# A change to a kernel

A Trainium2 kernel in raw Bass. Each change is traced through the code before it is run; then its result is given, and at the end why.

## The inputs

From the reference program:

~~~python
D_MODEL = 1024
BATCH = 1
SEQ = 512
DEPTH = 2
N_META = 16
HG_HEADS = 8
HG_KDIM = 128
HG_VDIM = 128
HG_WIDTH = HG_HEADS * HG_VDIM
HG_QK_WIDTH = HG_HEADS * HG_KDIM
CHUNK = 16
AT_HEADS = 8
AT_HEAD_DIM = 64
AT_WIDTH = AT_HEADS * 2 * AT_HEAD_DIM
MIX_WIDTH = HG_WIDTH + AT_WIDTH
Q_BLOCK = 128
ROPE_THETA = 10000.0
NORM_EPS = 1e-6
F_FLOOR = 1e-30
IN_COLS = (HG_QK_WIDTH, HG_QK_WIDTH, HG_QK_WIDTH, HG_WIDTH, HG_WIDTH,
           AT_WIDTH, AT_WIDTH, AT_WIDTH, AT_WIDTH)
IN_WIDTH = 9216
kernel_name = "hymba_hgrn2_diffattn_encoder"
_drawn_inputs = setup_inputs
def setup_inputs(seed: int = 0) -> dict:
    key = jax.random.key(seed)
    ks = jax.random.split(key, 10)
    f32 = jnp.float32
    return {
        "x": jax.random.normal(ks[0], (BATCH, SEQ, D_MODEL), f32),
        "meta_tokens": jax.random.normal(ks[1], (N_META, D_MODEL), f32),
        "norm_g": 1.0 + 0.02 * jax.random.normal(ks[2], (DEPTH, D_MODEL), f32),
        "w_in": jax.random.normal(ks[3], (DEPTH, D_MODEL, IN_WIDTH), f32) * D_MODEL ** -0.5,
        "hg_lb_logits": jax.random.normal(ks[4], (DEPTH, 2, HG_QK_WIDTH), f32),
        "hg_norm_g": 1.0 + 0.02 * jax.random.normal(ks[5], (DEPTH, HG_VDIM), f32),
        "diff_lambda": 0.1 * jax.random.normal(ks[6], (DEPTH, 4, AT_HEAD_DIM), f32),
        "diff_subln_g": 1.0 + 0.02 * jax.random.normal(ks[7], (DEPTH, 2 * AT_HEAD_DIM), f32),
        "w_out": jax.random.normal(ks[8], (DEPTH, MIX_WIDTH, D_MODEL), f32) * MIX_WIDTH ** -0.5,
        "final_norm_g": 1.0 + 0.02 * jax.random.normal(ks[9], (D_MODEL,), f32),
    }
def setup_inputs(seed=0):
    import zlib
    import numpy as np
    out = dict(_drawn_inputs(seed))
    spreads = {}
    factors = {'hg_norm_g': 4.737, 'diff_subln_g': 6.23, 'final_norm_g': 2.855}
    for name, (base, spread) in spreads.items():
        noise = np.random.default_rng([zlib.crc32(name.encode()), seed]).standard_normal(out[name].shape)
        drawn = base * np.exp(spread * noise) if base else spread * noise
        out[name] = jnp.asarray(drawn.astype(out[name].dtype))
    for name, factor in factors.items():
        out[name] = (out[name] * factor).astype(out[name].dtype)
    return out
~~~

## The kernel

This version passes the check below. Parts that the changes do not touch are left out, as marked.

~~~python
import math
from contextlib import ExitStack
import concourse.bass as bass
import numpy as np
from concourse import mybir
P = 128
DEPTH = 2
D_MODEL = 1024
N_META = 16
SEQ = 512
T = N_META + SEQ
HALF = T // 2
HG_HEADS = 8
AT_HEADS = 8
AT_HEAD_DIM = 64
HEADS = HG_HEADS + AT_HEADS
KT = D_MODEL // P
IN_TILES = 9216 // P
OUT_TILES = D_MODEL // P
NORM_EPS = 1e-6
F_FLOOR = 1e-30
ROPE_THETA = 10000.0
N_CHUNKS = SEQ // P
LEVELS = 8
META_LEVELS = 5
HG_TILES = ("zf", "zb", "q", "v", "g")
AT_TILES = ("aq", "ak", "av", "ag")
LAST = DEPTH - 1
REAL_ONLY = ("q", "g", "aq", "ag", "outA", "outB", "outC")
STAGE_USE = {"zf": 0, "zb": 1, "g": 2, "aq": 0, "ak": 1, "ag": 2}
TOTALS_AT = {}
_at = 0
for _m in (2, 4, 8, 16, 32, 64, 128):
    TOTALS_AT[_m] = _at
    _at += T // _m
TOTALS = _at
EARLY_TILES = 4
EARLY_K = KT - 1
def layer_units():
    units = []
    for c in range(HEADS):
        units += [(what, c, i, c - 1) for i, what in enumerate(HG_TILES if c < HG_HEADS else AT_TILES)]
        if c == HG_HEADS + 1:
            units += [("outA", c, j, c - 1) for j in range(OUT_TILES)]
    units += [("outB", HEADS, j, HEADS - 1) for j in range(EARLY_TILES)]
    units += [("outB", HEADS, j, HEADS) for j in range(EARLY_TILES, EARLY_TILES + 2)]
    units += [("outC", HEADS, 0, HEADS)]
    return units + [("outB", HEADS, j, HEADS) for j in range(EARLY_TILES + 2, OUT_TILES)]
UNITS = layer_units()
LAYER_UNITS = len(UNITS)
FIRST_UNIT = {c: next(i for i, u in enumerate(UNITS) if u[1] == c and u[0] != "outA") for c in range(HEADS)}
OUT_A_END = max(i for i, u in enumerate(UNITS) if u[0] == "outA") + 1
OUT_B = UNITS.index(("outB", HEADS, 0, HEADS - 1))
OUT_LATE = OUT_B + EARLY_TILES
OUT_C = OUT_LATE + 2
TILE_ORDER = (EARLY_TILES, EARLY_TILES + 1, *range(EARLY_TILES), *range(EARLY_TILES + 2, OUT_TILES))
TURN_KEYS = LEVELS + 1
HG_STEPS = LEVELS + 5
KF, KB, QB, QF = range(4)
TURNS = LEVELS - 1
READY = LEVELS + 1
AT_STEPS = 2 * 6 + 1
HG_FEED = (2, 3, 3, 3, 3, 3, 4, 4, 3, 3, 3, 4, 2)
AT_FEED = (3, 3, 3, 2, 2, 3, 2, 3, 2, 3, 2, 2, 2)
LAST_FEED = (2, 2, 1, 1, 3, 3, 3, 3, 2, 3, 2, 2, 1)
STACK_AFTER = {FIRST_UNIT[c] + (12 if c == HG_HEADS + 1 else 6): c - HG_HEADS for c in range(HG_HEADS, HEADS)}
def steps_of(c):
    return HG_STEPS if c < HG_HEADS else AT_STEPS
def mix_step(c):
    return HG_STEPS - 2 if c < HG_HEADS else 3
def stack_step(c):
    return HG_STEPS - 2 if c < HG_HEADS else 2 * 5 - 1
def share_fed(c, s):
    shares = HG_FEED if c < HG_HEADS else AT_FEED if c < HEADS - 1 else LAST_FEED
    return sum(shares[:s + 1]) / sum(shares)
def fed_units(c):
    fed = [i for i, u in enumerate(UNITS) if u[3] == c]
    return fed[0], fed[-1] + 1
def pieces_per_unit(c):
    return EARLY_K if c == HEADS - 1 else KT
def pieces_by(c, s):
    if s < 0:
        return 0
    first, last = fed_units(c)
    pieces = (last - first) * pieces_per_unit(c)
    return round(share_fed(c, s) * pieces)
def units_after(c, s):
    first, _ = fed_units(c)
    n = pieces_per_unit(c)
    return range(first + pieces_by(c, s - 2) // n, first + pieces_by(c, s - 1) // n)
def unit_of(tile):
    return next(i for i, u in enumerate(UNITS) if u[0] == "outB" and u[2] == tile)
def short(l, what):
    return l == LAST and what in REAL_ONLY
def query_chunks(l):
    return N_CHUNKS + (l < LAST)
def before(a, full, per):
    return full * min(a, LAST * per) + (full - 1) * max(a - LAST * per, 0)
def turned(n):
    return before(n, 2, HEADS)
def units_left(c):
    return units_after(c, steps_of(c)) if c >= 0 else ()
def units_followed(c, s):
    if c == HG_HEADS - 1:
        first = fed_units(c)[0]
        units = {TURN_KEYS: [first], TURN_KEYS + 1: [first + 1, first + 2]}.get(s, [])
    elif not HG_HEADS < c < HEADS - 1:
        units = [*units_after(c, s)]
    elif s % 2 == 1:
        units = [*units_after(c, s - 2), *units_after(c, s - 1)]
    else:
        units = []
    if s == 1 and c > 0:
        units = [*units_not_followed(c - 1), *units]
    return units
def units_not_followed(c):
    end = steps_of(c)
    late = [i for t in (end - 2, end - 1) for i in units_after(c, t)] if HG_HEADS < c < HEADS - 1 else []
    return [*late, *units_left(c)]
def encoder_trunk(nc, x_t, w_units, norm_g, lb_logits, hg_gain, lambdas, at_gain, final_g,
                  level_masks, identity, rope, out_t):
    f32 = mybir.dt.float32
    f32r = mybir.dt.float32r
    i32 = mybir.dt.int32
    ALU = mybir.AluOpType
    ACT = mybir.ActivationFunctionType
    X = mybir.AxisListType.X
    N_RAW = 2
    N_CUT = 3
    ctx = ExitStack()
    with ctx:
        def sb(name, shape, dt=f32):
            return ctx.enter_context(nc.sbuf_tensor(name, shape, dt))
        def sem(name):
            return ctx.enter_context(nc.semaphore(name))
        h = sb("h", [P, KT, T])
        u_hi = sb("u_hi", [P, KT, T], f32r)
        u_lo = sb("u_lo", [P, KT, T], f32r)
        mix_hi = sb("mix_hi", [P, 8, T], f32r)
        mix_lo = sb("mix_lo", [P, 8, T], f32r)
        w_raw = sb("w_raw", [P, N_RAW, KT, P])
        w_hi = sb("w_hi", [P, N_CUT, KT, P], f32r)
        w_lo = sb("w_lo", [P, N_CUT, KT, P], f32r)
        masks = sb("masks", [P, LEVELS - 1, P], i32)
        ident = sb("ident", [P, P])
        ones = sb("ones", [P, P])
        cos_sin = sb("cos_sin", [P, 2, T])
        g_in = sb("g_in", [P, DEPTH, KT])
        g_final = sb("g_final", [P, KT])
        g_hg = sb("g_hg", [P, DEPTH])
        g_at = sb("g_at", [P, DEPTH])
        lb = sb("lb", [P, DEPTH, 2 * HG_HEADS])
        one_minus_lb = sb("one_minus_lb", [P, DEPTH, 2 * HG_HEADS])
        lb_work = sb("lb_work", [P, 4, 2 * HG_HEADS])
        lam_sum = sb("lam_sum", [P, DEPTH, 2])
        lam = sb("lam", [P, DEPTH])
        stage = sb("stage", [P, 2, 2, T])
# ... lines 158 to 190 left out
        proj = [ctx.enter_context(nc.psum_tensor(f"proj{i}", [P, 2, 512], f32)) for i in range(2)]
        pair = ctx.enter_context(nc.psum_tensor("pair", [P, 2, 512], f32))
        main = ctx.enter_context(nc.psum_tensor("main", [P, 512], f32))
        meta = ctx.enter_context(nc.psum_tensor("meta", [P, 512], f32))
# ... lines 195 to 201 left out
        hi_cut = sem("hi_cut")
        lo_cut = sem("lo_cut")
        unit_done = sem("unit_done")
# ... lines 205 to 258 left out
        def chunk(c):
            return slice(N_META + c * P, N_META + (c + 1) * P)
        def evac_count(t):
            return t // 2 + 1
        def last_out(l, j):
            return pair if j % 2 == 0 else proj[(l * LAYER_UNITS + OUT_C) % 2]
        def squares(j):
            return slice((j % N_CHUNKS) * P, (j % N_CHUNKS + 1) * P)
        def two(ap):
            return ap.rearrange("p (h n) -> p h n", h=2)
        def block_half(x, m, half):
            first = 0 if m < N_META else N_META
            return x[:, :, first:T].rearrange("p a (b h m) -> p a b h m", h=2, m=m)[:, :, :, half, :]
        def block_totals(a, m, half):
            n = (T if m <= N_META else SEQ) // m
            skip = 1 if m == N_META else 0
            src = gate_f[:, a, 0:T] if m == 1 else \
                totals[:, a, TOTALS_AT[m] + skip:TOTALS_AT[m] + n]
            return src.rearrange("p a (b h) -> p a b h", h=2)[:, :, :, half]
        def grown(l, what, bank):
            return bank[:, 0, 0:SEQ] if short(l, what) else bank[:, :, both]
        def rows_of(l, what, x):
            return x[:, N_META:T] if short(l, what) else two(x)
        def tokens(l, what):
            return slice(N_META if short(l, what) else 0, T)
        def normed(n):
            return slice(N_META if n == DEPTH else 0, T)
        def normed_halves(n):
            return ((0, slice(0, SEQ), normed(n)),) if n == DEPTH else \
                tuple((b, both, keys) for b, keys in enumerate(halves))
        def u_out(k):
            if k < 4:
                return decay[:, k, N_META:T]
            return ops[:, 0, k - 4, N_META:T]
        def halves_of(c, first, m, cols_at, n):
            at = ops[:, c % 2, first, cols_at:cols_at + n]
            return bass.AP(tensor=at.tensor, offset=at.offset,
                           ap=[[8 * T, P], [2 * m, n // (2 * m)], [T + m, 2], [1, m]])
        def moved_halves(c, first, m):
            at = 0 if m < N_META else N_META
            whole = halves_of(c, first, m, at, T - at)
            part, blocks, half, one = whole.ap
            return bass.AP(tensor=whole.tensor, offset=whole.offset, ap=[part, half, blocks, one])
        def facing_totals(m, first):
            at = gate_f[:, :, 0:T] if m == 1 else totals[:, :, TOTALS_AT[m]:TOTALS]
            skip = 1 if m == N_META else 0
            n_pairs = (T if m < N_META else SEQ) // (2 * m)
            across = at.ap[1][0]
            start, stride = (skip + 1, across - 1) if first == KF else (across + skip + 1, -across - 1)
            return bass.AP(tensor=at.tensor, offset=at.offset + start,
                           ap=[at.ap[0], [stride, 2], [2, n_pairs], [0, m]])
# ... lines 310 to 312 left out
            def stack_other(a):
                sp.wait_ge(stack_hi, 4 * (a + 1))
                for comp, rows in enumerate(comps):
                    sp.dma_start(k_stack[comps[1 - comp], comp, :].bitcast(f32),
                                 k_stack[rows, comp, :].bitcast(f32)).then_inc(stacked, 16)
                sp.wait_ge(stack_lo, 4 * a + 2)
                for comp, rows in enumerate(comps):
                    sp.dma_start(q_stack[comps[1 - comp], comp, :].bitcast(f32), gate_f[rows, 2, :])\
                        .then_inc(stacked, 16)
# ... lines 322 to 341 left out
        def _(pool):
# ... lines 343 to 351 left out
            def cut_low(u):
                pool.wait_ge(hi_cut, u + 1)
                pool.tensor_tensor(w_lo[:, u % N_CUT, :, :], w_raw[:, u % N_RAW, :, :],
                                   w_hi[:, u % N_CUT, :, :].bitcast(f32), ALU.subtract)\
                    .then_inc(lo_cut, 1)
            def invert_rms(n):
                pool.wait_ge(sq_ready, n + 1)
                if n > 0:
                    pool.wait_ge(o_scaled, n)
                pool.tensor_scalar(o_inv[:, :], o_sums[:, :], P * NORM_EPS, None, ALU.add)\
                    .then_inc(pool_step, 1)
                pool.wait_ge(pool_step, n + 1)
                pool.tensor_tensor(o_inv[:, :], o_inv[:, :], minus_half[:, :], ALU.pow)\
                    .then_inc(o_inv_ready, 1)
            def cut_mixed(n):
                pool.wait_ge(mix_hi_ready, n + 1)
                ts = tokens(n // HEADS, "outA")
                pool.tensor_tensor(mix_lo[:, n % 8, ts], mixed_t[:, ts],
                                   mix_hi[:, n % 8, ts].bitcast(f32), ALU.subtract)\
                    .then_inc(mix_lo_ready, 1)
            for u in range(N_CUT):
                cut_low(u)
            for l in range(DEPTH):
                base = l * LAYER_UNITS
                def follow(units):
                    for i in units:
                        if base + i + N_CUT < DEPTH * LAYER_UNITS:
                            cut_low(base + i + N_CUT)
                follow(range(len(HG_TILES)))
                for c in range(HEADS):
                    n = l * HEADS + c
                    for s in range(steps_of(c)):
                        if s == mix_step(c) and c > 0:
                            cut_mixed(n - 1)
                        follow(units_after(c, s))
                    invert_rms(n)
                    follow(units_left(c))
                cut_mixed(l * HEADS + HEADS - 1)
                follow(range(OUT_LATE, LAYER_UNITS))
        @block.scalar
        def _(act):
            own = [0]
            first_squares = [0]
            def step(ins):
                own[0] += 1
                ins.then_inc(act_step, 1)
                return own[0]
            def cut_high(u):
                act.wait_ge(raw_in[u % N_RAW], 16 * (u // N_RAW + 1))
                if u >= N_CUT:
                    act.wait_ge(unit_done, u - N_CUT + 1)
                act.activation(w_hi[:, u % N_CUT, :, :], w_raw[:, u % N_RAW, :, :], ACT.Copy)\
                    .then_inc(hi_cut, 1)
# ... lines 405 to 418 left out
            def root(n):
                act.wait_ge(h_sq_summed, n + 1)
                if n == DEPTH:
                    act.activation(sq[:, normed(n)], pair[:, 0, 0:SEQ], ACT.Sqrt, bias=eps_count[:, :])\
                        .then_inc(root_ready, 1)
                else:
                    act.activation(two(sq[:, :]), pair[:, :, both], ACT.Sqrt, bias=eps_count[:, :])\
                        .then_inc(root_ready, 1)
            def load_root_table():
                step(act.activation(warm[:, :], eps_count[:, :], ACT.Sqrt))
            def cut_u(l):
                for k in range(KT):
                    act.wait_ge(u_ready, l * KT + k + 1)
                    act.activation(u_hi[:, k, :], qk_dec[:, (k % 4) // 2, k % 2, :], ACT.Copy)\
                        .then_inc(u_hi_ready, 1)
            def evacuate(l, i):
                what, c, j, _ = UNITS[i]
                t = l * LAYER_UNITS + i
                src = grown(l, what, proj[t % 2])
                act.wait_ge(unit_done, t + 1)
                if what not in ("outA", "outB", "outC"):
                    use = (l * HEADS + c) * 3 + STAGE_USE.get(what, 0)
                    if what in HG_TILES and l * HG_HEADS + c > 0:
                        act.wait_ge(k_scaled, 2 * (l * HG_HEADS + c))
                    if what not in ("q", "v", "av") and use >= 2:
                        act.wait_ge(stage_read, use - 1)
                    a, b = (rows_of(l, what, stage[:, use % 2, x, :]) for x in range(2))
                    done = evacuated[t % 2]
                    if what in ("zf", "zb"):
                        d = 0 if what == "zf" else 1
                        row = d * HG_HEADS + c
                        if t == 0:
                            act.wait_ge(bounds_ready, 1)
                        step(act.activation(a, src, ACT.Sigmoid))
                        act.activation(b, src, ACT.Sigmoid, scale=-1.0).then_inc(done, 1)
                        act.wait_ge(done, evac_count(t))
                        act.activation(ops[:, c % 2, (KF, KB)[d], :], stage[:, use % 2, 1, :], ACT.Copy,
                                       scale=one_minus_lb[:, l, row:row + 1]).then_inc(k_scaled, 1)
                    elif what == "q":
                        g = l * HG_HEADS + c
                        if g > 0:
                            act.wait_ge(level_done, (g - 1) * LEVELS + 1)
                            act.wait_ge(qk_ready, (g - 1) * READY + 2)
                        act.activation(rows_of(l, what, q_raw), src, ACT.Copy).then_inc(done, 1)
                    elif what in ("v", "av"):
                        act.activation(two(v_t[:, :]), src, ACT.Copy).then_inc(done, 1)
                    elif what in ("g", "ag"):
                        if what == "g":
                            step(act.activation(a, src, ACT.Sigmoid))
                        else:
                            step(act.activation(a, src, ACT.Tanh, scale=0.5))
                        act.activation(b, src, ACT.Copy).then_inc(done, 1)
                    else:
                        act.activation(a, src, ACT.Copy,
                                       scale=AT_HEAD_DIM ** -0.5 if what == "aq" else 1.0)\
                            .then_inc(done, 1)
                if t + N_CUT < DEPTH * LAYER_UNITS:
                    cut_high(t + N_CUT)
            def copy_v(n):
                act.wait_ge(v_turned, n + 1)
                step(act.activation(v_main[:, :, :], main[:, :].rearrange("p (c n) -> p c n", c=4), ACT.Copy))
                act.activation(v_meta[0:N_META, :], meta[0:N_META, 0:P], ACT.Copy).then_inc(v_ready, 1)
            def scale_output(n):
                act.wait_ge(o_inv_ready, n + 1)
                chunks = query_chunks(n // HEADS)
                for j in range(chunks):
                    rows = P if j < N_CHUNKS else N_META
                    ins = act.activation(o_rows[0:rows, j, :], o_rows[0:rows, j, :], ACT.Copy,
                                         scale=o_inv[0:rows, j:j + 1])
                    if j < chunks - 1:
                        step(ins)
                    else:
                        ins.then_inc(o_scaled, 1)
            def copy_diagonal(g):
                act.wait_ge(level_done, g * LEVELS + 1)
                act.activation(score[:, :, :], pair[:, 0, :].rearrange("p (c n) -> p c n", c=N_CHUNKS),
                               ACT.Copy).then_inc(level_read, 1)
            def copy_keys(g, c, lv):
# ... lines 497 to 502 left out
                m = 2 ** (lv - 1)
                first = 0 if m < N_META else N_META
                dst = k_level[:, lv % 2, first:T].rearrange("p (b h m) -> p b h m", h=2, m=m)
                act.activation(dst, halves_of(c, KF, m, first, T - first), ACT.Copy).then_inc(k_copied, 1)
            def hgrn(l, c, s):
                n, g = l * HEADS + c, l * HG_HEADS + c
# ... lines 509 to 512 left out
                if 2 <= s <= TURNS:
                    copy_keys(g, c, s)
                if s == 2 and c > 0:
                    scale_output(n - 1)
                if s == TURN_KEYS:
                    copy_v(n)
                    act.wait_ge(k_turned, 2 * g + 1)
                    act.activation(cols[:, 0:4, :], pair[:, 0, :].rearrange("p (c n) -> p c n", c=4),
                                   ACT.Copy).then_inc(k_ready, 1)
                if s == TURN_KEYS + 1:
                    act.wait_ge(k_turned, 2 * g + 2)
                    step(act.activation(cols[:, 4:7, :],
# ... lines 525 to 547 left out
            def attend(l, c, s):
# ... lines 549 to 551 left out
                if i < chunks:
                    rows = P if i < 4 else N_META
                    if comp == 0 and i >= 2:
                        act.wait_ge(p_ready, chunks_before + i - 1)
                    act.wait_ge(max_ready, 2 * chunks_before + 2 * i + comp + 1)
# ... lines 557 to 559 left out
                if s == 1:
                    copy_v(n)
                if comp == 0 and 2 <= i < 2 + chunks:
                    j = i - 2
                    rows = P if j < 4 else N_META
# ... lines 565 to 581 left out
                    if j == 0:
                        first_squares[0] = own[0]
                if comp == 1 and 1 <= i < 1 + chunks:
                    j = i - 1
                    rows = P if j < 4 else N_META
                    act.wait_ge(p_turned, chunks_before + j + 1)
                    step(act.activation(cols[:, 0:4, 0:rows],
                                        main[:, :].rearrange("p (c n) -> p c n", c=4)[:, :, 0:rows],
                                        ACT.Copy))
                    act.activation(cols[0:N_META, 4, 0:rows], meta[0:N_META, 0:rows], ACT.Copy)\
                        .then_inc(pt_ready, 1)
            def stack_high(l, c):
                a = l * AT_HEADS + c - HG_HEADS
                act.wait_ge(stage_read, 3 * (l * HEADS + c) + 2)
                for i, stack in enumerate((q_stack, k_stack)):
                    for comp, rows in enumerate(comps):
                        act.activation(stack[rows, comp, :], gate_f[rows, i, :], ACT.Copy)\
                            .then_inc(stack_hi, 1)
            def round_mixed(l, c):
                n = l * HEADS + c
                if c >= HG_HEADS:
                    act.wait_ge(unit_done, l * LAYER_UNITS + OUT_A_END)
                act.wait_ge(mixed, n + 1)
                ts = tokens(l, "outA")
                act.activation(mix_hi[:, c % 8, ts], mixed_t[:, ts], ACT.Copy).then_inc(mix_hi_ready, 1)
            act.wait_ge(ones_set, 4)
            act.wait_ge(pads_set, 5)
            load_root_table()
            for k in range(KT):
                square_h(0, k)
            cut_high(0)
            root(0)
            for u in range(1, N_CUT):
                cut_high(u)
            for l in range(DEPTH):
                cut_u(l)
                if l == 0:
                    act.wait_ge(lb_max, 1)
                    act.activation(lb_work[:, 0:2, :], lb_work[:, 0:2, :], ACT.Exp).then_inc(lb_exp, 1)
                    act.wait_ge(lb_max, 2)
                    act.activation(lam_sum[:, :, :], lam_sum[:, :, :], ACT.Exp).then_inc(lb_exp, 1)
                for i in range(len(HG_TILES)):
                    evacuate(l, i)
                for c in range(HEADS):
                    for s in range(steps_of(c)):
                        (hgrn if c < HG_HEADS else attend)(l, c, s)
                        if s == stack_step(c) and HG_HEADS <= c + 1 < HEADS:
                            stack_high(l, c + 1)
                        if s == mix_step(c) and c > 0:
                            round_mixed(l, c - 1)
                        for i in [*(units_left(c - 1) if s == 0 else ()), *units_after(c, s)]:
                            evacuate(l, i)
                for i in units_left(HEADS - 1):
                    evacuate(l, i)
                round_mixed(l, HEADS - 1)
                act.wait_ge(act_step, own[0])
                load_root_table()
                k = 0
                for i in range(OUT_LATE, LAYER_UNITS):
                    if i < OUT_C:
                        evacuate(l, i)
                    for _ in range(EARLY_TILES if i == OUT_C else 1):
                        square_h(l + 1, k)
                        k += 1
                    if i >= OUT_C:
                        evacuate(l, i)
                root(l + 1)
        @block.vector
        def _(dve):
            own = [0]
            def step(ins):
                own[0] += 1
                ins.then_inc(dve_step, 1)
                return own[0]
            def after(w):
                dve.wait_ge(dve_step, w)
            def prepare_lower_bounds():
                dve.wait_ge(consts_in, 16 * 8)
                w = step(dve.tensor_tensor(lb_work[:, 2, :], lb[:, 0, :], lb[:, 1, :], ALU.max))
                after(w)
                step(dve.tensor_tensor(lb_work[:, 0, :], lb[:, 0, :], lb_work[:, 2, :], ALU.subtract))
                dve.tensor_tensor(lb_work[:, 1, :], lb[:, 1, :], lb_work[:, 2, :], ALU.subtract)\
                    .then_inc(lb_max, 1)
                w = step(dve.tensor_tensor(lam_prod[:, :, :], lam_in[:, :, 0, :], lam_in[:, :, 1, :],
                                           ALU.mult))
                after(w)
                dve.tensor_reduce(lam_sum[:, :, :].rearrange("p a b -> p (a b)"), lam_prod[:, :, :],
                                  axis=X, op=ALU.add).then_inc(lb_max, 1)
                dve.wait_ge(lb_exp, 1)
                w = step(dve.tensor_tensor(lb_work[:, 2, :], lb_work[:, 0, :], lb_work[:, 1, :], ALU.add))
                after(w)
                w = step(dve.reciprocal(lb_work[:, 3, :], lb_work[:, 2, :]))
                after(w)
                step(dve.tensor_tensor(lb_work[:, 0, :], lb_work[:, 0, :], lb_work[:, 3, :], ALU.mult))
                w = step(dve.tensor_tensor(lb_work[:, 1, :], lb_work[:, 1, :], lb_work[:, 3, :], ALU.mult))
                after(w)
                w = step(dve.tensor_tensor(lb_work[:, 2, :], lb_work[:, 0, :], lb_work[:, 1, :], ALU.add))
                after(w)
# ... lines 680 to 686 left out
                for l in range(DEPTH):
# ... lines 688 to 692 left out
                    step(dve.tensor_scalar(g_at[:, l:l + 1], g_at[:, l:l + 1],
                                           math.sqrt(P) * (1.0 - init) * 0.5, None, ALU.mult))
                step(dve.tensor_scalar(g_hg[:, :], g_hg[:, :], math.sqrt(P), None, ALU.mult))
                w = step(dve.tensor_scalar(g_final[:, :], g_final[:, :], math.sqrt(D_MODEL), None, ALU.mult))
                after(w)
            def add_squares(n, k):
                dve.wait_ge(h_sq, n * KT + k + 1)
                if k > 1:
                    dve.wait_ge(h_sq_added, n * (KT - 2) + k - 1)
                ts = normed(n)
                dve.tensor_tensor(sq[:, ts], decay[:, 0, ts] if k == 1 else sq[:, ts], decay[:, k % 4, ts],
                                  ALU.add).then_inc(h_sq_added, 1)
            def invert_roots(n):
                dve.wait_ge(root_ready, n + 1)
                after(step(dve.reciprocal(sq[:, normed(n)], sq[:, normed(n)])))
# ... lines 708 to 722 left out
            def norm_out():
                invert_roots(DEPTH)
                for k in range(KT):
                    dve.scalar_tensor_tensor(u_out(k), h[:, k, N_META:T], g_final[:, k:k + 1],
                                             sq[:, N_META:T], ALU.mult, ALU.mult).then_inc(out_ready, 1)
            def follow(l, i):
                what, c, j, _ = UNITS[i]
                t = l * LAYER_UNITS + i
                n = l * HEADS + c
# ... lines 732 to 739 left out
                if what == "outC":
                    for tile in range(EARLY_TILES):
                        first = l * LAYER_UNITS + unit_of(tile)
                        dve.wait_ge(evacuated[first % 2], evac_count(first))
                        if tile < EARLY_TILES - 1:
                            dve.wait_ge(last_done, l * (EARLY_TILES - 1) + tile + 1)
# ... lines 746 to 758 left out
                if what in ("zf", "zb"):
# ... lines 760 to 763 left out
                    after(w)
                    dve.tensor_scalar(gate_f[:, d, :], a, F_FLOOR, None, ALU.max)\
                        .then_inc(stage_read, 1)
                elif what == "g":
# ... lines 768 to 781 left out
            def stack_low(a):
                for i, stack in enumerate((q_stack, k_stack)):
                    for comp, rows in enumerate(comps):
                        dve.wait_ge(stack_hi, 4 * a + 2 * i + comp + 1)
                        low = gate_f[rows, 2, :] if i == 0 else k_low[rows, comp, :]
                        dve.tensor_tensor(low, gate_f[rows, i, :], stack[rows, comp, :].bitcast(f32),
                                           ALU.subtract).then_inc(stack_lo, 1)
            def copy_level(g, lv):
                dve.wait_ge(level_done, g * LEVELS + lv + 1)
                src = pair[:, lv % 2, :].rearrange("p (c n) -> p c n", c=N_CHUNKS)
                dve.wait_ge(level_read, g * LEVELS + lv)
                mask = masks[:, lv - 1, :].unsqueeze(1).to_broadcast([P, N_CHUNKS, P])
                dve.copy_predicated(score[:, :, :], mask, src).then_inc(level_read, 1)
# ... lines 795 to 806 left out
            def total_pairs(lv):
                m = 2 ** (lv - 1)
                first = 0 if m < N_META else N_META
                n_pairs = (T - first) // (2 * m)
                out_at = TOTALS_AT[2 * m]
                if lv > 1:
                    after(made["totals"])
                made["totals"] = step(dve.tensor_tensor(
                    totals[:, :, out_at:out_at + n_pairs],
                    block_totals(slice(0, 2), m, 0), block_totals(slice(0, 2), m, 1), ALU.mult))
# ... lines 817 to 837 left out
            def widen_queries(g, c, lv):
                m = 2 ** (lv - 1)
                dve.wait_ge(qk_ready, g * READY + lv + 1)
                dve.wait_ge(level_done, g * LEVELS + lv + 1)
                queries = moved_halves(c, QB, m)
                dve.tensor_tensor(queries, queries, facing_totals(m, QB), ALU.mult).then_inc(qk_ready, 1)
# ... lines 844 to 867 left out
            def scale_output(n):
                dve.wait_ge(o_inv_ready, n + 1)
                rows = o_rows[:, 0:N_CHUNKS, :]
                ins = dve.tensor_tensor(rows, rows, o_inv[:, 0:N_CHUNKS].unsqueeze(2)
                                        .to_broadcast([P, N_CHUNKS, P]), ALU.mult)
                if n // HEADS < LAST:
                    step(ins)
                    rows = o_rows[0:N_META, N_CHUNKS, :]
                    ins = dve.tensor_scalar(rows, rows, o_inv[0:N_META, N_CHUNKS:N_CHUNKS + 1], None, ALU.mult)
                ins.then_inc(o_scaled, 1)
            def gate_main(l, c):
                n = l * HEADS + c
                gain = g_hg[:, l:l + 1] if c < HG_HEADS else g_at[:, l:l + 1]
                dve.wait_ge(o_turned, turned(n) + 1)
                dve.wait_ge(stage_read, 3 * n + 3)
                if n > 0:
                    dve.wait_ge(mix_lo_ready, n)
                ins = dve.scalar_tensor_tensor(mixed_t[:, N_META:T], main[:, :], gain,
                                               gates[:, c % 2, N_META:T], ALU.mult, ALU.mult)
                if l < LAST:
                    step(ins)
                else:
                    ins.then_inc(mixed, 1)
            def gate_meta(l, c):
                if l == LAST:
                    return
                gain = g_hg[:, l:l + 1] if c < HG_HEADS else g_at[:, l:l + 1]
                dve.wait_ge(o_turned, turned(l * HEADS + c) + 2)
                dve.scalar_tensor_tensor(mixed_t[:, 0:N_META], meta[:, 0:N_META], gain,
                                         gates[:, c % 2, 0:N_META], ALU.mult, ALU.mult).then_inc(mixed, 1)
            def hgrn(l, c, s):
                n, g = l * HEADS + c, l * HG_HEADS + c
                if s == 0:
                    start_operands(l, c)
                elif s == 1:
                    widen_keys(g, c, 1)
                    total_pairs(1)
                elif s <= LEVELS:
                    lv = s - 1
                    widen_queries(g, c, lv)
                    if lv < TURNS:
                        widen_keys(g, c, lv + 1)
                    copy_level(g, lv)
                    if lv < TURNS:
                        total_pairs(lv + 1)
                    if lv == META_LEVELS - 1 and l < LAST:
                        copy_meta_levels(g)
                elif s == TURN_KEYS:
                    if c > 0:
                        gate_main(l, c - 1)
                elif s == TURN_KEYS + 1:
                    chain_back(g)
                elif s == TURN_KEYS + 2:
                    chain_forward(g)
                    if c > 0:
                        gate_meta(l, c - 1)
            def row_max(a, i, comp):
                rows = P if i < 4 else N_META
                dve.wait_ge(s_done, 2 * before(a, 5, AT_HEADS) + 2 * i + comp + 1)
                dve.tensor_reduce(neg_max[0:rows, i % 2, comp:comp + 1], pair[0:rows, :, both],
                                  axis=mybir.AxisListType.XY, op=ALU.max, negate=True)\
                    .then_inc(max_ready, 1)
            def attend(l, c, s):
                a = l * AT_HEADS + c - HG_HEADS
                i, comp = s // 2, s % 2
                chunks, chunks_before = query_chunks(l), before(a, 5, AT_HEADS)
                if i < chunks:
                    row_max(a, i, comp)
                if s == 1:
                    scale_output(l * HEADS + c - 1)
                elif s == 2:
                    gate_main(l, c - 1)
                    gate_meta(l, c - 1)
                if comp == 0 and 1 <= i < 1 + chunks:
                    j = i - 1
                    r = slice(0, P if j < 4 else N_META)
                    dve.wait_ge(exp_done, 2 * chunks_before + 2 * j + 2)
                    w = step(dve.reciprocal(row_inv[r, j % 2, :], row_sum[r, j % 2, :]))
                    after(w)
                    w = step(dve.scalar_tensor_tensor(row_inv[r, j % 2, 1:2], row_inv[r, j % 2, 1:2],
                                                      lam[r, l:l + 1], row_sum[r, j % 2, 0:1],
                                                      ALU.mult, ALU.mult))
                    if j >= 2:
                        dve.wait_ge(p_turned, chunks_before + j - 1)
                    after(w)
                    e0, e1 = decay[r, 2 * (j % 2), :], decay[r, 2 * (j % 2) + 1, :]
                    dve.scalar_tensor_tensor(qk_dec[r, j % 2, 0, :], e1, row_inv[r, j % 2, 1:2], e0,
                                             ALU.mult, ALU.add).then_inc(p_ready, 1)
            for k in range(1, KT - 1):
                add_squares(0, k)
            dve.wait_ge(gain_in, 16)
            for k in range(KT):
                dve.wait_ge(x_in[k], 16)
            after(step(dve.tensor_scalar(g_in[:, :, :], g_in[:, :, :], math.sqrt(D_MODEL), None, ALU.mult)))
            for l in range(DEPTH):
                norm_u(l)
                if l == 0:
                    prepare_lower_bounds()
                for i in range(len(HG_TILES) - 1):
                    follow(l, i)
                for c in range(HEADS):
                    for s in range(steps_of(c)):
                        (hgrn if c < HG_HEADS else attend)(l, c, s)
                        if c == 0 and s == 1:
                            follow(l, len(HG_TILES) - 1)
                        if s == stack_step(c) + 1 and HG_HEADS <= c + 1 < HEADS:
                            stack_low(l * AT_HEADS + c + 1 - HG_HEADS)
                        for i in units_followed(c, s):
                            follow(l, i)
                scale_output(l * HEADS + HEADS - 1)
                for i in units_not_followed(HEADS - 1):
                    follow(l, i)
                gate_main(l, HEADS - 1)
                gate_meta(l, HEADS - 1)
                for i in range(OUT_LATE, LAYER_UNITS):
                    follow(l, i)
                    if i > OUT_C:
                        add_squares(l + 1, TILE_ORDER.index(UNITS[i][2]) - 1)
            norm_out()
        @block.tensor
        def _(pe):
            def piece(l, i, k):
                what, c, j, _ = UNITS[i]
                t = l * LAYER_UNITS + i
                if k == 0:
                    pe.wait_ge(lo_cut, t + 1)
                    if t >= 2:
                        pe.wait_ge(evacuated[t % 2], evac_count(t - 2))
                    if what == "outA":
                        pe.wait_ge(mix_lo_ready, l * HEADS + HG_HEADS)
                if i == OUT_B or (i == OUT_LATE and k == EARLY_K):
                    pe.wait_ge(mix_lo_ready, l * HEADS + HG_HEADS + k + 1)
                last_k = (EARLY_K if OUT_B <= i < OUT_LATE else KT) - 1
                if i == 0:
                    pe.wait_ge(u_lo_ready, l * KT + k + 1)
                hi, lo = (mix_hi, mix_lo) if what in ("outA", "outB") else (u_hi, u_lo)
                wh, wl = w_hi[:, t % N_CUT, k, :], w_lo[:, t % N_CUT, k, :]
                for w, x, p in ((wh, hi, 0), (wh, lo, 1), (wl, hi, 2)):
                    for n, cols_n in enumerate((slice(N_META, T),) if short(l, what) else halves):
                        out = proj[t % 2][:, n, 0:SEQ if short(l, what) else HALF]
                        ins = pe.matmul(out, w, x[:, k, cols_n],
                                        start=(k == 0 and p == 0), stop=(k == last_k and p == 2))
                if k == last_k:
                    ins.then_inc(unit_done, 1)
            def last_piece(l, tile):
                t = l * LAYER_UNITS + OUT_C
                if tile == 0:
                    pe.wait_ge(lo_cut, t + 1)
                elif tile == 1:
                    pe.wait_ge(evacuated[t % 2], evac_count(t - 2))
                else:
                    pe.wait_ge(last_added, l * (EARLY_TILES - 1) + tile - 1)
                wh, wl = w_hi[:, t % N_CUT, tile, :], w_lo[:, t % N_CUT, tile, :]
                for w, x, p in ((wh, mix_hi, 0), (wh, mix_lo, 1), (wl, mix_hi, 2)):
                    for n, cols_n in enumerate((slice(N_META, T),) if l == LAST else halves):
                        out = last_out(l, tile)[:, n, 0:SEQ if l == LAST else HALF]
                        ins = pe.matmul(out, w, x[:, EARLY_K, cols_n],
                                        start=(p == 0), stop=(p == 2))
                ins.then_inc(last_done if tile < EARLY_TILES - 1 else unit_done, 1)
            def feed(l, c, s):
                first, _ = fed_units(c)
                in_unit = pieces_per_unit(c)
                for q in range(pieces_by(c, s - 1), pieces_by(c, s)):
                    piece(l, first + q // in_unit, q % in_unit)
            def sum_squares(n):
                if n == 0:
                    pe.wait_ge(ones_set, 4)
                pe.wait_ge(h_sq_added, (n + 1) * (KT - 2))
                for b, cols_out, cols_n in normed_halves(n):
                    pe.matmul(pair[:, b, cols_out], ones[:, :], sq[:, cols_n], start=True, stop=False)
                pe.wait_ge(h_sq, (n + 1) * KT)
                for b, cols_out, cols_n in normed_halves(n):
                    ins = pe.matmul(pair[:, b, cols_out], ones[:, :], decay[:, (KT - 1) % 4, cols_n],
                                    start=False, stop=True)
                ins.then_inc(h_sq_summed, 1)
            def turn_v(l, c):
                if l == 0 and c == 0:
                    pe.wait_ge(consts_in, 16 * 8)
                t = l * LAYER_UNITS + FIRST_UNIT[c] + (3 if c < HG_HEADS else 2)
                pe.wait_ge(evacuated[t % 2], evac_count(t))
                if l * HEADS + c > 0:
                    pe.wait_ge(o_taken, l * HEADS + c)
                for j in range(N_CHUNKS):
                    pe.transpose(main[:, j * P:(j + 1) * P], v_t[:, chunk(j)], ident[:, :])
                pe.transpose(meta[0:N_META, 0:P], v_t[:, 0:N_META], ident[:, :]).then_inc(v_turned, 1)
            def level(l, g, c, lv):
                pe.wait_ge(qk_ready, g * READY + lv + 1)
                if lv >= 2:
                    pe.wait_ge(level_read, g * LEVELS + lv - 1)
                if lv >= 1:
                    pe.wait_ge(k_copied, g * TURNS + lv)
                def operands(at, n):
                    if lv == 0:
                        return k_sum[:, at:at + n], q_raw[:, at:at + n]
                    return k_level[:, lv % 2, at:at + n], halves_of(c, QB, 2 ** (lv - 1), at, n)
                if lv < META_LEVELS and l < LAST:
                    k, q = operands(0, N_META)
                    pe.matmul(meta[0:N_META, lv * N_META:(lv + 1) * N_META], k, q, start=True, stop=True)
                for j in range(N_CHUNKS):
                    k, q = operands(N_META + j * P, P)
                    ins = pe.matmul(pair[:, lv % 2, j * P:(j + 1) * P], k, q, start=True, stop=True)
                ins.then_inc(level_done, 1)
            def turn_main(n):
                pe.wait_ge(o_scaled, n + 1)
                for j in range(N_CHUNKS):
                    ins = pe.transpose(main[:, j * P:(j + 1) * P], o_rows[:, j, :], ident[:, :])
                ins.then_inc(o_turned, 1)
            def turn_meta(n):
                if n // HEADS == LAST:
                    return
                pe.transpose(meta[:, 0:P], o_rows[:, N_CHUNKS, :], ident[:, :])\
                    .then_inc(o_turned, 1)
            def hgrn(l, c, s):
                n, g = l * HEADS + c, l * HG_HEADS + c
                if 1 <= s <= LEVELS:
                    if s == 1 and n > 0:
                        pe.wait_ge(o_taken, n)
                        if c > 0:
                            pe.wait_ge(states_ready, g)
                    level(l, g, c, s - 1)
                    if s == LEVELS:
                        if l < LAST:
                            pe.wait_ge(meta_read, g + 1)
                        turn_v(l, c)
                elif s == TURN_KEYS:
                    pe.wait_ge(k_widened, (g + 1) * TURNS)
                    pe.wait_ge(level_read, g * LEVELS + 7)
# ... lines 1095 to 1099 left out
                    if c > 0:
                        turn_main(n - 1)
                elif s == TURN_KEYS + 1:
                    pe.wait_ge(level_read, g * LEVELS + 8)
                    for j in range(N_CHUNKS - 1):
# ... lines 1105 to 1111 left out
                    ins.then_inc(kv_done, 1)
                elif s == TURN_KEYS + 2:
                    pe.wait_ge(k_ready, 2 * g + 2)
                    pe.matmul(pair[:, 1, 0:P], cols[:, 7, :], v_meta[:, :], start=True, stop=True)
# ... lines 1116 to 1140 left out
            def attend(l, c, s):
# ... lines 1142 to 1154 left out
                    for b, keys in enumerate(halves):
                        pe.matmul(pair[0:rows, b, both], q_stack[:, comp, cs], k_stack[:, comp, keys],
                                  start=True, stop=False)
                        ins = pe.matmul(pair[0:rows, b, both], q_stack[:, comp, cs], k_low[:, comp, keys],
                                        start=False, stop=True)
                    ins.then_inc(s_done, 1)
                if s == 1:
                    turn_v(l, c)
                if s == 2:
                    pe.wait_ge(v_ready, n + 1)
                    turn_main(n - 1)
                    turn_meta(n - 1)
                if comp == 0 and 2 <= i < 2 + chunks:
                    j = i - 2
                    pe.wait_ge(pt_ready, chunks_before + j + 1)
                    for kk in range(4):
                        pe.matmul(meta[:, 0:P], cols[:, kk, :], v_main[:, kk, :],
                                  start=(kk == 0), stop=False)
                    pe.matmul(meta[:, 0:P], cols[:, 4, :], v_meta[:, :],
                              start=False, stop=True).then_inc(pv_done, 1)
                if comp == 1 and 1 <= i < 1 + chunks:
                    j = i - 1
                    rows = P if j < 4 else N_META
                    if j == 0:
                        pe.wait_ge(mixed, n)
                    else:
                        pe.wait_ge(pv_read, before(a, 4, AT_HEADS) + j)
                    pe.wait_ge(p_ready, chunks_before + j + 1)
                    p = qk_dec[0:rows, j % 2, 0, :]
                    for kk in range(4):
                        pe.transpose(main[:, kk * P:kk * P + rows], p[:, chunk(kk)], ident[0:rows, 0:rows])
                    pe.transpose(meta[0:N_META, 0:rows], p[:, 0:N_META], ident[0:rows, 0:rows])\
                        .then_inc(p_turned, 1)
            sum_squares(0)
            for l in range(DEPTH):
                for k in range(KT + 1):
                    if k < KT:
                        piece(l, 0, k)
                    if k > 0:
                        piece(l, 1, k - 1)
                for i in range(2, len(HG_TILES)):
                    for k in range(KT):
                        piece(l, i, k)
                for c in range(HEADS):
                    for s in range(steps_of(c)):
                        (hgrn if c < HG_HEADS else attend)(l, c, s)
                        feed(l, c, s)
                for k in range(EARLY_K - 2):
                    piece(l, OUT_LATE, k)
                pe.wait_ge(o_taken, (l + 1) * HEADS)
                turn_main(l * HEADS + HEADS - 1)
                turn_meta(l * HEADS + HEADS - 1)
                for k in range(EARLY_K - 2, EARLY_K):
                    piece(l, OUT_LATE, k)
                for k in range(EARLY_K):
                    piece(l, OUT_LATE + 1, k)
                piece(l, OUT_LATE, EARLY_K)
                piece(l, OUT_LATE + 1, EARLY_K)
                last_piece(l, 0)
                last_piece(l, 1)
                for i in range(OUT_C + 1, LAYER_UNITS):
                    for k in range(KT):
                        if i == OUT_C + 1 and k == KT // 2:
                            last_piece(l, 2)
                        if i == OUT_C + 1 and k == EARLY_K:
                            last_piece(l, 3)
                        piece(l, i, k)
                sum_squares(l + 1)
def packed_weights(w_in, w_out):
    units = np.empty((DEPTH * LAYER_UNITS, P, KT, P), w_in.dtype)
    turn = np.arange(P).reshape(2, 2, 32).transpose(0, 2, 1).reshape(P)
    group = {"q": 0, "zf": 1, "zb": 2, "v": 3, "g": 4, "aq": 5, "ak": 6, "av": 7, "ag": 8}
    for l in range(DEPTH):
        for i, (what, c, j, _) in enumerate(UNITS):
            if what == "outC":
                tile = w_out[l][-P:].reshape(P, KT, P).transpose(1, 0, 2).reshape(D_MODEL, P)
            elif what in ("outA", "outB"):
                rows = slice(0, D_MODEL) if what == "outA" else slice(D_MODEL, 2 * D_MODEL)
                tile = w_out[l][rows, j * P:(j + 1) * P]
            else:
                at = group[what] * D_MODEL + (c % HG_HEADS) * P
                tile = w_in[l][:, at:at + P]
                if what in ("aq", "ak"):
                    tile = tile[:, turn]
            units[l * LAYER_UNITS + i] = tile.reshape(KT, P, P).transpose(1, 0, 2)
    return units
def constants():
    s, t = np.meshgrid(np.arange(P), np.arange(P), indexing="ij")
    level = np.zeros((P, P), np.int64)
    for lv in range(1, LEVELS):
        level[(s ^ t) >= 2 ** (lv - 1)] = lv
    masks = np.stack([(level == lv) for lv in range(1, LEVELS)], axis=1).astype(np.int32)
    inv = np.float32(ROPE_THETA) ** (-np.arange(0, AT_HEAD_DIM, 2, dtype=np.float32) / np.float32(AT_HEAD_DIM))
    ang = np.arange(T, dtype=np.float32)[None, :] * inv.astype(np.float32)[:, None]
    rope = np.empty((P, 2, T), np.float32)
    row = np.arange(P)
    pair = (row % AT_HEAD_DIM) // 2
    rope[:, 0] = np.cos(ang)[pair]
    rope[:, 1] = np.sin(ang)[pair] * np.where(row % 2 == 0, -1.0, 1.0)[:, None]
    return masks, np.eye(P, dtype=np.float32), rope
def kernel(x, meta_tokens, norm_g, w_in, hg_lb_logits, hg_norm_g, diff_lambda, diff_subln_g,
# ... lines 1256 to 1279 left out
    args = [nc.dram_tensor(k, v.shape, mybir.dt.from_np(v.dtype), kind="ExternalInput").ap()
            for k, v in arrays.items()]
    out = nc.dram_tensor("out_t", (KT, P, SEQ), mybir.dt.float32, kind="ExternalOutput").ap()
# ... lines 1283 to 1286 left out
~~~

## The check

Each version is built for the chip and then run in the instruction-level simulator with its race detector on. The run must end, and the outputs must be finite and agree with the reference within bounds. A version can fail by a data race, a semaphore race, a deadlock, NaN or inf, wrong values, a read of memory that it has not written, or a refusal by the build. The simulator fills memory that was never written with NaN and refuses most reads of bytes that still belong to an earlier tile.

## Change 1, to the kernel above

~~~diff
--- before.py
+++ after.py
@@ -103,13 +103,13 @@
 def units_followed(c, s):
     if c == HG_HEADS - 1:
         first = fed_units(c)[0]
-        units = {TURN_KEYS: [first], TURN_KEYS + 1: [first + 1, first + 2]}.get(s, [])
+        units = {TURN_KEYS: [first], TURN_KEYS + 2: [first + 1, first + 2]}.get(s, [])
     elif not HG_HEADS < c < HEADS - 1:
         units = [*units_after(c, s)]
     elif s % 2 == 1:
-        units = [*units_after(c, s - 2), *units_after(c, s - 1)]
+        units = [i for t in (s - 2, s - 1) for i in units_after(c, t) if UNITS[i][0] != "ak"]
     else:
-        units = []
+        units = [i for t in (s - 3, s - 2) for i in units_after(c, t) if UNITS[i][0] == "ak"]
     if s == 1 and c > 0:
         units = [*units_not_followed(c - 1), *units]
     return units
@@ -625,12 +625,12 @@
                 for c in range(HEADS):
                     for s in range(steps_of(c)):
                         (hgrn if c < HG_HEADS else attend)(l, c, s)
-                        if s == stack_step(c) and HG_HEADS <= c + 1 < HEADS:
-                            stack_high(l, c + 1)
                         if s == mix_step(c) and c > 0:
                             round_mixed(l, c - 1)
                         for i in [*(units_left(c - 1) if s == 0 else ()), *units_after(c, s)]:
                             evacuate(l, i)
+                        if s == stack_step(c) and HG_HEADS <= c + 1 < HEADS:
+                            stack_high(l, c + 1)
                 for i in units_left(HEADS - 1):
                     evacuate(l, i)
                 round_mixed(l, HEADS - 1)
@@ -933,7 +933,7 @@
                 chunks, chunks_before = query_chunks(l), before(a, 5, AT_HEADS)
                 if i < chunks:
                     row_max(a, i, comp)
-                if s == 1:
+                if s == 0:
                     scale_output(l * HEADS + c - 1)
                 elif s == 2:
                     gate_main(l, c - 1)
@@ -1197,15 +1197,16 @@
                         piece(l, i, k)
                 for c in range(HEADS):
                     for s in range(steps_of(c)):
+                        if c == HG_HEADS and s == 0:
+                            feed(l, c, s)
                         (hgrn if c < HG_HEADS else attend)(l, c, s)
-                        feed(l, c, s)
-                for k in range(EARLY_K - 2):
+                        if c > HG_HEADS or s > 0:
+                            feed(l, c, s)
+                for k in range(EARLY_K):
                     piece(l, OUT_LATE, k)
                 pe.wait_ge(o_taken, (l + 1) * HEADS)
                 turn_main(l * HEADS + HEADS - 1)
                 turn_meta(l * HEADS + HEADS - 1)
-                for k in range(EARLY_K - 2, EARLY_K):
-                    piece(l, OUT_LATE, k)
                 for k in range(EARLY_K):
                     piece(l, OUT_LATE + 1, k)
                 piece(l, OUT_LATE, EARLY_K)
~~~

### Trace

1. The diff, in order.
 - `units_followed`, head 7: units first+1 and first+2 move from step 10 to step 11 of the Vector queue.
 - `units_followed`, heads 9 to 14: "ak" units move to even steps. This touches `stage`, `gate_f`, `stage_read`.
 - Scalar loop: `stack_high` now comes after the step's `evacuate` calls. This touches `stack_hi`, `q_stack`, `k_stack`.
 - Vector `attend`: `scale_output` at s == 0 instead of 1. This touches `o_rows`, `o_inv_ready`, `o_scaled`.
 - Tensor loop: `feed` is called before `attend` for c == 8, s == 0, and otherwise only under `c > HG_HEADS or s > 0`. This touches `proj`, `w_hi`, `w_lo`, `lo_cut`, `evacuated`, `unit_done`.
 - Tensor tail: all seven early pieces of OUT_LATE now precede the `o_taken` wait and turns.

2. Head 7 follow. HG_FEED sums to 40 and 32 pieces are fed, so the cumulative counts are 2, 4, 6, 9, 11, 14, 17, 20, 22, 25, 27, 30, 32. "ak" is complete at 17 pieces (step 6) and "av" at 25 (step 9), so `units_after` gives "av" at step 10. Following both at Vector step 11 comes after their evacuation and before `stack_low` at step 12. `stack_high` sits at Scalar step 11 and waits for `stage_read`, which the Vector follow at step 11 supplies. `units_after(7, 11)` is range(25//8, 27//8), which is empty, so the moved `stack_high` passes no `evacuate` call there. `chain_forward` and part of `follow` are left out; the printed waits show no cycle here.

3. Heads 9 to 14. AT_FEED sums to 32, with cumulative counts 3, 6, 9, 11, 13, 16, 18, 21, 23, 26, 28, 30, 32. "aq" comes at t = 3, "ak" at t = 6, "av" at t = 10, and "ag" is left over. Odd steps cover t = s-2, s-1: "aq" at 5 and "av" at 11. Even steps cover t = s-3, s-2: "ak" at 8. The last even step, 12, covers t = 9, 10, and `units_not_followed` covers 11 and 12. Is anything lost or doubled? No: the pairs are the same pairs, one step later, and `stack_low` at step 10 still follows "ak".

4. `scale_output` at s == 0. It waits for `o_inv_ready` of the previous head. Pool's `invert_rms` for that head is issued after all its steps and before `follow(units_left(c))`, so it needs nothing from the new head. PE's `turn_main` at s == 2 still waits on `o_scaled`. Closed by that wait, on the printed lines.

5. Tensor loop, small c. For c = 0, s = 0: `c == HG_HEADS and s == 0` is false, and `c > HG_HEADS or s > 0` is false too. So `feed(l, 0, 0)` is never issued. `pieces_by(0, 0)` is 2 (5 units, 40 pieces), so q = 0 and 1 are dropped: pieces k = 0 and k = 1 of unit 5. At s = 1, `feed` runs q from `pieces_by(c, 0)` = 2 to 5, hence k = 2, 3, 4. The same omission recurs for c = 1 to 7 in both layers.

6. What left with piece k = 0? The lines `pe.wait_ge(lo_cut, t + 1)` and `pe.wait_ge(evacuated[t % 2], evac_count(t - 2))`, and `start=(k == 0 and p == 0)`. For t = 5 these were lo_cut >= 6 and evacuated[1] >= 2. Does another wait cover them before k = 2 of unit 5? PE's last `lo_cut` wait is 5, at unit 4. Then step 1 issues `level(l, 0, 0, 0)`, whose visible wait is `qk_ready` >= 1. That is produced on the Vector queue in `start_operands`, which is left out; the operands `k_sum` and `q_raw` depend on units 0 to 2. The next PE wait, `k_copied`, belongs to step 2, after the step 1 feed.

7. Writer of the bytes: Pool's `cut_low(5)` writes `w_lo[:, 2, :, :]` and signals `lo_cut` 6. PE reads `w_lo[:, 2, 2, :]` in the third product of piece k = 2. Printed code awaits `lo_cut` on PE only, apart from omitted loader lines that may use it to recycle `w_raw`. Could the order arrive through such a loader? Recycling slot 1 would let raw unit 7 in, then `cut_high(7)`, which Scalar issues after `evacuate(0, 4)`. Nothing that level 0 visibly awaits comes from so late: keys come from units 0 and 1, the query from unit 2. Even if `follow` on "v" waits for unit 3's evacuation, that orders `cut_high(5)` and not Pool's subtraction. So the Pool write and PE read of `w_lo` slot 2 have no ordering edge. The engines are independent and the Trainium skill's architecture page says they synchronize only through semaphores.

8. On `proj[1]`: unit 3 ("v") is read by Scalar while unit 5's k = 2 writes without the evacuation wait. Whether omitted lines order this pair is unseen; it is a second candidate, and a bank sharing one as well. Separately, no matmul of unit 5 has `start`, so the written bits from unit 3 make it add to stale sums, as the Trainium skill's PSUM page states. Two k slices are missing too. Values would be wrong even on a kind schedule.

9. c = 8, s = 0: 12 units, 96 pieces, 3/32 of 96 = 9. The feed therefore covers all of the first unit and k = 0 of the second. That k = 0 waits for evacuation of t-2, which is head 8's "ag". `units_left(7)` is range(30//8, 32//8), exactly "ag", and Scalar evacuates it after `attend(l, 8, 0)`. That call waits on `max_ready`, Vector's `row_max` waits on `s_done`, and PE produces `s_done` in `attend`, now behind the feed. This is a closed cycle: the run would also hang at head 8 of layer 0.

10. Tail. Seven pieces of OUT_LATE ahead of `o_taken` use mix tiles 0 to 6. k = 0 of the unit waits for `lo_cut` and the evacuation of t-2, an outB unit fed by head 14 or earlier. Mix tiles 0 to 6 were already awaited through OUT_B's per-k waits, up to k = 6. Nothing here needs head 15's turn, so this hunk closes.

11. Ranking. The unfed pieces strike at head 0, step 1, with the unordered `w_lo` slot 2 read, long before the head 8 cycle. With the race detector on, the forecast is a data race first.

Verdict before the run: it fails with a data race (chance of passing: 1 in 100).

### Result

The version failed with a data race.

~~~text
RaceCondition: Single-core race (core 0)
READ(w_hi) without proper synchronization with prior op WRITE(w_hi) which is Activation instruction #33, but this READ is only synchronized with Activation instructions through #32.
Prior Instruction I-1200 : ACT Activation wait:S[unit_done]>=3 out=[dt.float32r@w_hi_set+2048:[[3072, 128], [1, 1024]]] in=[dt.float32@w_raw_set+1024:[[2048, 128], [1, 1024]], 0, 1, 0] func=ActivationFunctionType.Copy  update:S[hi_cut]++1
Current Instruction I-8111 :  PE Matmult out=[dt.float32@proj1_set:[[1024, 128], [1, 264]]] in=[dt.float32r@u_hi_set+1056:[[4224, 128], [1, 264]], dt.float32r@w_hi_set+2304:[[3072, 128], [1, 128]]] start_tensor_calc=False stop_tensor_calc=False tile_size=(128, 128) tile_position=(0, 0) 
~~~

## Trying a fix

Steps 5 to 7 found this. The write of `w_hi+2048` under `unit_done` >= 3 is `cut_high(5)`, slot 2; the PE read at `w_hi+2304` is k = 2 of unit 5, whose k = 0 with the `lo_cut` wait was dropped. Step 9's cycle sits in the same lines.

~~~diff
--- before.py
+++ after.py
@@ -1198,9 +1198,6 @@
                 for c in range(HEADS):
                     for s in range(steps_of(c)):
-                        if c == HG_HEADS and s == 0:
-                            feed(l, c, s)
                         (hgrn if c < HG_HEADS else attend)(l, c, s)
-                        if c > HG_HEADS or s > 0:
-                            feed(l, c, s)
+                        feed(l, c, s)
                 for k in range(EARLY_K):
                     piece(l, OUT_LATE, k)
~~~

Each head and step feeds once again, so every unit has its k = 0 piece with both waits and the `start` flag. Head 8 feeds after `attend`, so Scalar can reach the evacuation of "ag" and the cycle is gone. The later follows, the moved `stack_high`, the earlier `scale_output` and the tail all stay. The remaining risk is an ordering inside the left-out parts of `follow` or `chain_forward`; the printed waits show none. Chance of passing: 82 in 100.

The patched version passed the check.

The pass confirms that one `feed(l, c, s)` after the call for every head and step cures the race; the patched version was not run on a chip. With these lines in place, head 8 closes no cycle either. The patch gives up the earlier feed at head 8, step 0. By the printed waits only piece 8, k = 0 of the second unit, closed that cycle, so a lead of fewer pieces stays open. The kept hunks passed together, and none was tested alone.

## Why change 1 failed

The rule comes from the code and the message: only a wait orders PE's read of a weight slot after the write that fills it, and `piece` has that wait at k == 0 alone. Before the change, `lo_cut` >= 6 at k = 0 of unit 5 covered both tensors, because `cut_low` waits for `hi_cut` 6 before it subtracts.

A chip would be harmed too (not run): two k slices are missing, and without `start` the Trainium skill's PSUM page says matmuls add where bits are set.

The trace in hindsight. The forecast was right. Steps 5 and 6 decided it: the dropped k = 0 piece took its waits along. Step 7 settled on `w_lo`, and step 11 says the fault strikes "with the unordered `w_lo` slot 2 read"; the reported read is `w_hi`, in the first product. Step 7's remark that a "v" follow could order `cut_high(5)` rested on left-out lines, and the message shows no such order.

Step 10 is false in "an outB unit fed by head 14 or earlier": t-2 is OUT_B + 2, whose last field is HEADS - 1, so head 15 feeds it; the step's conclusion stands. Step 6 is off in "The next PE wait, `k_copied`": `level` at step 2 first waits for `qk_ready` >= 2 and only later for `k_copied`. Both come after the step 1 feed, so its conclusion stands too.

Step 9's cycle holds by the printed waits (not run). The restored feeds also remove step 8's faults.

To carry over. When a loop's work call is split under two conditions, tabulate them for every head and step, and check that each piece is issued exactly once. If a piece with k == 0 drops out, list the waits and the start flag that only it carried.
